# A change to a kernel

A Trainium2 kernel in Tile for eight cores. Each change is traced through the code before it is run; then its result is given, and at the end why.

## The inputs

From the reference program:

~~~python
D_MODEL = 1024
BATCH = 1
SEQ = 256
DEPTH = 2
N_META = 16
PREFIX = 128
BLOCK_Q = 128
N_EVEN = (DEPTH + 1) // 2
N_ODD = DEPTH // 2
POOL_WINDOWS = (2, 4, 8, 16)
N_POOL = len(POOL_WINDOWS)
POOL_GROUP = D_MODEL // 8
POOL_WIDTH = N_POOL * POOL_GROUP
DIFF_HEADS = 4
DIFF_QK_DIM = D_MODEL // 16
DIFF_V_DIM = 2 * DIFF_QK_DIM
DIFF_QK_WIDTH = DIFF_HEADS * 2 * DIFF_QK_DIM
DIFF_WIDTH = DIFF_HEADS * DIFF_V_DIM
EVEN_IN = POOL_WIDTH + 2 * DIFF_QK_WIDTH + DIFF_WIDTH
EVEN_MIX = POOL_WIDTH + DIFF_WIDTH
GLA_HEADS = 4
GLA_DK = D_MODEL // 2 // GLA_HEADS
GLA_DV = D_MODEL // GLA_HEADS
GLA_RANK = 16
GLA_TAU = 16.0
GLA_CHUNK = 64
ODD_IN = 2 * GLA_HEADS * GLA_DK + 2 * GLA_HEADS * GLA_DV + GLA_RANK
N_EXPERTS = 16
N_GROUPS = 4
EXPERTS_PER_GROUP = N_EXPERTS // N_GROUPS
TOP_K = 2
D_EXPERT = 512
ALPHA = (2.0 * DEPTH) ** 0.25
BETA = (8.0 * DEPTH) ** -0.25
kernel_name = 'hybrid_pool_diffattn_gla_groupmoe_deepnorm'
~~~

The reference program's inputs, by name, type and shape, before any split over the cores:

~~~text
x: bfloat16 [1, 256, 1024]
meta: bfloat16 [16, 1024]
even_w_in: bfloat16 [1, 1024, 2048]
pool_w: bfloat16 [1, 4, 128, 128]
pool_scale: bfloat16 [1, 512]
diff_lq1: bfloat16 [1, 64]
diff_lk1: bfloat16 [1, 64]
diff_lq2: bfloat16 [1, 64]
diff_lk2: bfloat16 [1, 64]
diff_subln: bfloat16 [1, 128]
even_w_out: bfloat16 [1, 1024, 1024]
odd_w_in: bfloat16 [1, 1024, 3088]
gla_gate_w2: bfloat16 [1, 16, 512]
gla_gate_b: bfloat16 [1, 512]
gla_head_norm: bfloat16 [1, 256]
odd_w_out: bfloat16 [1, 1024, 1024]
ln_mix_g: bfloat16 [2, 1024]
ln_mix_b: bfloat16 [2, 1024]
ln_ffn_g: bfloat16 [2, 1024]
ln_ffn_b: bfloat16 [2, 1024]
router_w: bfloat16 [1024, 16]
router_bias: bfloat16 [16]
moe_w_gate: bfloat16 [2, 16, 1024, 512]
moe_w_up: bfloat16 [2, 16, 1024, 512]
moe_w_down: bfloat16 [2, 16, 512, 1024]
~~~

## The kernel

This version passes the check below. Parts that the changes do not touch are left out, as marked.

~~~python
import numpy as np
from concourse import mybir
import concourse.bass as bass
F32 = mybir.dt.float32
BF = mybir.dt.bfloat16
HF = mybir.dt.float16
BF_NP = mybir.dt.np(BF)
AF = mybir.ActivationFunctionType
OP = mybir.AluOpType
AX = mybir.AxisListType
GROUPS = [list(range(8))]
ALPHA = 4.0 ** 0.25
NT = 272
TILES = ((0, 16), (16, 128), (144, 128))
CAP = 64
BAND = ((0, 32, 272), (16, 160, 0), (144, 272, 144))
def input_shard_spec():
    quad = ("core_a", "core_b")
    full = ("core_a", "core_b", "hbm")
    return {
        "moe_w_gate": (None, full, None, None),
        "moe_w_up": (None, full, None, None),
# ... lines 23 to 29 left out
def _constants():
# ... lines 31 to 36 left out
    iota1 = np.broadcast_to(np.arange(1, CAP + 1)[None, :], (128, CAP))
    cst = np.concatenate([ident, neg, ustrict, tri, iota1], axis=1).astype(BF_NP)
    pool = np.zeros((4, 128, 304))
    invc = np.zeros((4, 17))
    for g, w in enumerate((2, 4, 8, 16)):
        cnt = np.minimum(t + 1, w)
        a = np.where((t[:, None] <= t[None, :]) & (t[:, None] > t[None, :] - w), 1.0, 0.0)
        a = a - np.diag(cnt)
        invc[g] = 1.0 / cnt[:17]
        for i, (lo, n) in enumerate(TILES):
            c0, c1, o = BAND[i]
            pool[g, :n, o : o + c1 - c0] = a[lo : lo + n, c0:c1]
# ... lines 49 to 54 left out
def kernel(tc, ins, outs):
# ... lines 56 to 62 left out
    V, S, T, GP, SP = nc.vector, nc.scalar, nc.tensor, nc.gpsimd, nc.sync
    ET = mybir.EngineType
    SYNC = mybir.DependencyInfo(mybir.DependencyClass.Sync, mybir.DependencyReason.SCHED_ONLY)
    NOSYNC = mybir.DependencyInfo(mybir.DependencyClass.NoSync, mybir.DependencyReason.SCHED_ONLY)
    def after(dma, gate):
        tc.add_manual_dep(dma.ins, gate.ins.name, SYNC, reason="pace the weight loads")
    from contextlib import ExitStack
    with ExitStack() as es:
        es.enter_context(nc.allow_non_contiguous_dma(reason="small strided loads"))
        es.enter_context(tc.manual_schedule(engines={ET.PE, ET.Activation, ET.DVE, ET.SP}))
        sb = es.enter_context(tc.sbuf_pool(name="sb", bufs=1))
        ps = es.enter_context(tc.psum_pool(name="ps", bufs=1))
        def st(shape, dt, name, tag=None):
            return sb.tile(shape, dt, name=name, tag=tag or name)
        n_ps = [0]
        def pt(shape, dt, tag):
            n_ps[0] += 1
            return ps.tile(shape, dt, name=f"{tag}_{n_ps[0]}", tag=tag, bufs={"a": 4, "b": 4}[tag])
        zer = st([128, 512], BF, "zer")
        V.memset(zer[:], 0.0)
        def warm(n, tag="a"):
            w_ps = pt([128, 512], F32, tag)
            for _ in range(n):
                T.matmul(w_ps[:], lhsT=zer[:, 0:128], rhs=zer[:], start=True, stop=True)
        kT = st([66, NT], HF, "kT")
        qT = st([66, NT], HF, "qT")
        GP.memset(qT[64:66, :], 1.0)
        kl = st([66, NT], HF, "kl")
        ql = st([66, NT], HF, "ql")
        GP.memset(ql[64:66, :], 0.0)
        GP.memset(kl[64:66, :], 0.0)
        pT = st([128, 3, 2, NT], HF, "pT")
        xt = st([128, 2, 1024], BF, "xt")
# ... lines 96 to 112 left out
        for i in range(2):
            S.dma_start(out=wA[:, :, 64 * i : 64 * i + 64], in_=wa_src[:, :, 1 + i, bass.ds(pid_a * 64, 64)])
        rwb = st([8, 128, 16], BF, "rwb", tag="rwb")
        S.dma_start(out=rwb[:], in_=ins["router_w"].rearrange("(k p) e -> k p e", p=128))
        S.preload_act_table_set("natural_log_exp_and_others")
        SP.dma_start(out=kT[64:66, :], in_=kaug_d[bass.ds(hid, 1), :, :].rearrange("a b c -> (a b) c"))
        for i in range(2):
            SP.dma_start(out=wA[:, :, 128 + 128 * i : 256 + 128 * i], in_=wa_src[:, :, 3 * i, bass.ds(hid * 128, 128)])
        AT = st([128, 304], BF, "AT")
        SP.dma_start(out=AT[:], in_=pool_d[bass.ds(hid, 1)].rearrange("a p t -> p (a t)"))
        invc = st([128, 17], F32, "invc")
        SP.dma_start(out=invc[:], in_=invc_d[bass.ds(hid, 1), :].to_broadcast([128, 17]))
        xo = st([34, 1024], BF, "xo")
        SP.dma_start(out=xo[0:32, :], in_=ins["x"][0, bass.ds(pid * 32, 32), :])
# ... lines 127 to 129 left out
        lamv = st([1, 4, 64], BF, "lamv")
        for i, nm in enumerate(("diff_lq1", "diff_lk1", "diff_lq2", "diff_lk2")):
            GP.dma_start(out=lamv[0:1, i, :], in_=ins[nm][:, :])
        pw = st([128, 128], BF, "pw")
        SP.dma_start(out=pw[:], in_=ins["pool_w"][0, 0])
        vecs = st([68, 128], BF, "vecs")
        for i, nm in enumerate(("pool_scale", "gla_gate_b", "gla_head_norm", "diff_subln")):
            GP.dma_start(out=vecs[64 + i : 65 + i, :], in_=ins[nm][:, :])
        for i, nm in enumerate(("ln_mix_g", "ln_mix_b", "ln_ffn_g", "ln_ffn_b")):
            GP.dma_start(out=vecs[16 * i : 16 * i + 16, :], in_=ins[nm].rearrange("l (k p) -> (l k) p", p=128))
        rbias = st([34, 16], BF, "rbias")
        wo, wg, wu, wd = {}, {}, {}, {}
# ... lines 142 to 146 left out
        def fold_a():
            g_ps = pt([16, 8, 128], BF, "a")
            for k in range(8):
                T.transpose(g_ps[:, k, :], wB[:, k, 512:528], ident)
            return g_ps
        def fold_b():
            for i in range(2):
                f_ps = pt([128, 4, 128], F32, "b")
                for k in range(4):
                    T.matmul(f_ps[:, k, :], lhsT=wgT[:, 4 * i + k, :], rhs=gw2[:], start=True, stop=True)
                S.copy(wgf[:, 4 * i : 4 * i + 4, :], f_ps[:])
        def load(dst, src, gate, pieces):
            for ix in pieces:
                d = SP.dma_start(out=dst[ix], in_=src[ix])
                if gate is not None:
                    after(d, gate)
        ALL = slice(None)
        def load_wo(l, ks=range(8), gate=None):
            if l not in wo:
                wo[l] = st([128, 8, 1024], BF, f"wo{l}", tag="wo")
            src = ins[("even_w_out", "odd_w_out")[l]][0].rearrange("(k p) c -> p k c", p=128)
            load(wo[l], src, gate, [(ALL, k) for k in ks])
        def alloc_moe(l):
            for e in range(2):
                for d_, nm in ((wg, "moe_w_gate"), (wu, "moe_w_up")):
                    d_[l, e] = st([128, 8, 512], BF, f"{nm}_{l}{e}", tag=f"{nm}_{l if d_ is wg else 0}{e}")
                wd[l, e] = st([128, 4, 1024], BF, f"wd_{l}{e}", tag=f"moe_w_gate_0{e}" if l else f"wd_0{e}")
        def load_gu(l, which, gate=None):
            for w, e, fh, kh in which:
                nm = ("moe_w_gate", "moe_w_up")[w]
                load((wg, wu)[w][l, e], ins[nm][l, e].rearrange("(k p) f -> p k f", p=128), gate, [(ALL, slice(4 * kh, 4 * kh + 4), slice(256 * fh, 256 * fh + 256))])
        def load_d(l, gate=None):
            for kh in range(2):
                for half in range(2):
                    for e in range(2):
                        load(wd[l, e], ins["moe_w_down"][l, e].rearrange("(k p) f -> p k f", p=128), gate, [(ALL, slice(2 * kh, 2 * kh + 2), slice(512 * half, 512 * half + 512))])
        def load_wB(gate, cols):
            srcs = {
                "g": (512, 16, 3072),
                "q": (0, 128, bass.ds(hid * 128, 128)),
                "k": (128, 128, bass.ds(hid * 128 + 512, 128)),
                "v": (256, 128, bass.ds(pid * 128 + 1024, 128)),
                "r": (384, 128, bass.ds(pid * 128 + 2048, 128)),
            }
            for c in cols:
                o, n, sl = srcs[c]
                if c == "g":
                    sl = slice(sl, sl + n)
                    after(SP.dma_start(out=gw2[:], in_=ins["gla_gate_w2"][0]), gate)
                for kh in (slice(0, 4), slice(4, 8)):
                    after(SP.dma_start(out=wB[:, kh, o : o + n], in_=wb_src[:, kh, sl]), gate)
        F0 = [(w, e, 0, kh) for w in range(2) for e in range(2) for kh in range(2)]
        F1 = [(w, e, 1, kh) for w in range(2) for e in range(2) for kh in range(2)]
        load_wo(0)
        SP.dma_start(out=cst[:, 256 : 512 + CAP], in_=cst_d[:, 256 : 512 + CAP])
        SP.dma_start(out=rbias[:], in_=ins["router_bias"][:].unsqueeze(0).to_broadcast([34, 16]))
        alloc_moe(0)
        ones = st([128, 128], BF, "ones")
        GP.memset(ones[:], 1.0)
        onesm = st([128, 128], BF, "onesm")
        GP.memset(onesm[:], 1.0 / 1024.0)
        avgf = st([128, 128], F32, "avgf")
        GP.memset(avgf[:], 1.0 / 1024.0)
        one_f = st([1, 128], F32, "one_f")
        GP.memset(one_f[:], 1.0)
        epsc = st([128, 2], F32, "epsc")
        GP.memset(epsc[:, 0:1], 1e-5)
        GP.memset(epsc[:, 1:2], 1e-6)
        kk = st([128, 4, NT], HF, "kk")
        cw = [st([128, 3, 4], HF, f"cw{l}") for l in range(2)]
        for l in range(2):
            GP.memset(cw[l][:], 0.0)
        vec = st([128, 68], F32, "vec")
        ln_g = {("mix", l): vec[:, 8 * l : 8 * l + 8] for l in range(2)}
        ln_b = {("mix", l): vec[:, 16 + 8 * l : 24 + 8 * l] for l in range(2)}
        ln_g.update({("ffn", l): vec[:, 32 + 8 * l : 40 + 8 * l] for l in range(2)})
        ln_b.update({("ffn", l): vec[:, 48 + 8 * l : 56 + 8 * l] for l in range(2)})
        pscale, gbias, hnorm = vec[:, 64:65], vec[:, 65:66], vec[:, 66:67]
        subln = st([128, 1], F32, "subln")
        nlam = st([128, 1], F32, "nlam")
        rw = st([128, 8, 16], F32, "rw")
        trih = st([16, 16], HF, "trih")
        iotah = st([128, CAP], HF, "iotah")
        trix = st([128, 256], BF, "trix")
        GP.memset(trix[:, 128:256], 1.0)
        def small_vectors():
            vec_ps = pt([128, 68], BF, "a")
            T.transpose(vec_ps[:], vecs[:], ident[0:68, 0:68])
            V.tensor_copy(vec[:], vec_ps[:])
        GP.memset(pT[:, 0], 0.0)
        lamp = st([1, 2, 64], F32, "lamp")
        GP.tensor_tensor(out=lamp[:], in0=lamv[:, 0:4:2, :], in1=lamv[:, 1:4:2, :], op=OP.mult)
        lams = st([1, 2], F32, "lams")
        lame = st([1, 2], F32, "lame")
        nlam1 = st([1, 1], F32, "nlam1")
        def lambda_bcast():
            GP.tensor_scalar(nlam1[:], lame[:, 0:1], -1.0, -0.2, op0=OP.mult, op1=OP.add)
            GP.tensor_tensor(out=nlam1[:], in0=lame[:, 1:2], in1=nlam1[:], op=OP.add)
            lam_ps = pt([128, 1], F32, "b")
            T.matmul(lam_ps[:], lhsT=one_f[:], rhs=nlam1[:], start=True, stop=True)
            return lam_ps
        xT = st([128, 8, NT], BF, "xT")
        warm(7)
        for i in range(2):
            for hh in range(2):
                xp = pt([128, 4, 128], BF, "a")
                for kq in range(4):
                    k = 4 * hh + kq
                    T.transpose(xp[:, kq, :], xt[:, i, k * 128 : (k + 1) * 128], ident)
                lo = TILES[1 + i][0]
                (V.tensor_copy if hh == 0 else S.copy)(xT[:, 4 * hh : 4 * hh + 4, lo : lo + 128], xp[:])
        xmp = pt([128, 8, 16], BF, "b")
        for k in range(8):
# ... lines 260 to 267 left out
        S.copy(kT[0:64, :], k0_ps[64:128, :])
        V.scalar_tensor_tensor(out=ql[0:64, :], in0=q0_ps[:], scalar=0.125, in1=qT[0:64, :], op0=OP.mult, op1=OP.subtract)
        V.tensor_tensor(kl[0:64, :], k0_ps[64:128, :], kT[0:64, :], op=OP.subtract)
        uv = st([128, 3, 256], HF, "uv")
        uvl = st([128, 3, 256], HF, "uvl")
        def uv_proj(i):
            lo, n = TILES[i]
            uv_ps = pt([128, 256], F32, "b")
            for k in range(8):
                T.matmul(uv_ps[:], lhsT=xT[:, k, lo : lo + 128], rhs=wA[:, k, 128:384], start=k == 0, stop=k == 7)
            uv_pss[i] = uv_ps
        def uv_out(i):
            uv_ps = uv_pss[i]
            S.copy(uv[:, i, :], uv_ps[:])
            V.tensor_tensor(uvl[:, i, :], uv_ps[:], uv[:, i, :], op=OP.subtract)
        uv_pss = {}
        def to_owner(eng_copy, dst, src):
            eng_copy(dst[:, :, 0:32], src[:, 16:NT].rearrange("p (s q) -> p s q", s=8))
            eng_copy(dst[:, :, 32:34], src[:, 0:16].rearrange("p (s q) -> p s q", s=8))
        pe, pb, pl, sm, nm_ = {}, {}, {}, {}, {}
        s_pss = {}
        def scores(i, part):
            lo, n = TILES[i]
            hi = lo + n
            if part == 0:
                s_ps = s_pss[i] = pt([128, NT], F32, "a")
                T.matmul(s_ps[:, 0:hi], lhsT=qT[:, lo : lo + 128], rhs=kT[:, 0:hi], start=True, stop=False)
                T.matmul(s_ps[:n, lo:hi], lhsT=ident[:, :n], rhs=negm[:, :n], start=False, stop=False)
                return
            s_ps = s_pss[i]
            T.matmul(s_ps[:, 0:hi], lhsT=ql[:, lo : lo + 128], rhs=kT[:, 0:hi], start=False, stop=False)
            T.matmul(s_ps[:, 0:hi], lhsT=qT[:, lo : lo + 128], rhs=kl[:, 0:hi], start=False, stop=True)
        def soft_a(i):
            lo, n = TILES[i]
            hi = lo + n
            nm_[i] = st([128, 1], F32, f"nm{i}")
            V.tensor_reduce(out=nm_[i][:n], in_=s_pss[i][:n, 0:hi], axis=AX.X, op=OP.max, negate=True)
            pe[i] = st([128, NT], F32, f"pe{i}")
            sm[i] = st([128, 1], F32, f"sm{i}")
            S.activation(pe[i][:n, 0:hi], s_pss[i][:n, 0:hi], AF.Exp, bias=nm_[i][:n], accum_out=sm[i][:n])
        def soft_b(i):
            lo, n = TILES[i]
            hi = lo + n
            pb[i] = st([128, NT], HF, f"pb{i}")
            S.activation(pb[i][:n, 0:hi], pe[i][:n, 0:hi], AF.Copy, scale=sm[i][:n])
            pl[i] = st([128, NT], HF, f"pl{i}")
            V.scalar_tensor_tensor(out=pl[i][:n, 0:hi], in0=pe[i][:n, 0:hi], scalar=sm[i][:n], in1=pb[i][:n, 0:hi], op0=OP.mult, op1=OP.subtract)
        def p_transpose(i, j, src_, dst_):
            lo, n = TILES[i]
            klo, kn = TILES[j]
            T.transpose(dst_[:kn, lo : lo + n], src_[i][:n, klo : klo + kn], identh[:n, :n])
        for part in range(2):
            for i in (2, 1, 0):
                scores(i, part)
        uv_proj(2)
        uv_proj(1)
# ... lines 324 to 334 left out
        def d_mm(i, first, last):
            c0, c1, o = BAND[i]
            for h_, w_ in enumerate((uv, uvl)):
                T.matmul(d_ps[:, c0:c1], lhsT=w_[:, i, 0:128], rhs=AT[:, o : o + c1 - c0], start=first and h_ == 0, stop=last and h_ == 1, skip_group_check=True)
        for i, j in ((2, 2), (2, 1), (1, 1), (2, 0), (1, 0), (0, 0)):
            for hl, src_ in enumerate((pb, pl)):
                p_transpose(i, j, src_, pt_ps[j][:, hl])
        d_mm(2, True, False)
        d_mm(1, False, False)
        d_mm(0, False, True)
        d32 = st([128, NT], F32, "d32")
        dh = st([128, NT], HF, "dh")
        dl = st([128, NT], HF, "dl")
        V.tensor_copy(pT[:, 1, :, 16:NT], pt_ps[1][:, :, 16:NT])
        S.copy(pT[:, 2, :, 144:NT], pt_ps[2][:, :, 144:NT])
        S.copy(pT[0:16, 0], pt_ps[0][0:16])
        V.tensor_scalar(d32[:, 16:NT], d_ps[:, 16:NT], invc[:, 16:17], None, op0=OP.mult)
        V.tensor_tensor(d32[:, 0:16], d_ps[:, 0:16], invc[:, 0:16], op=OP.mult)
        V.tensor_reduce(out=lams[:], in_=lamp[:], axis=AX.X, op=OP.add)
        o_ps = pt([128, NT], F32, "b")
        n_mm = 0
        for j in (1, 2, 0):
            klo = TILES[j][0]
            if j == 0:
                small_vectors()
            for v_, hl in ((uv, 0), (uvl, 0), (uv, 1)):
                T.matmul(o_ps[:, klo:NT], lhsT=v_[:, j, 128:256], rhs=pT[:, j, hl, klo:NT], start=n_mm == 0, stop=n_mm == 8, skip_group_check=True)
                n_mm += 1
        S.copy(dh[:], d32[:])
        S.activation(lame[:], lams[:], AF.Exp)
        V.tensor_tensor(dl[:], d32[:], dh[:], op=OP.subtract)
        yp_ps = pt([128, NT], F32, "a")
        T.matmul(yp_ps[:], lhsT=pw[:], rhs=dh[:], start=True, stop=False)
        rw_ps = pt([128, 16, 8], BF, "a")
        def rw_transposes(es_):
            for e in es_:
                T.transpose(rw_ps[:, e, :], rwb[:, :, e], ident[0:8, 0:8])
        rw_transposes(range(8))
        T.matmul(yp_ps[:], lhsT=pw[:], rhs=dl[:], start=False, stop=True)
        rw_transposes(range(8, 16))
        lam_ps = lambda_bcast()
        GP.memset(kk[:], 0.0)
        osend = st([128, 8, 34], F32, "osend")
        o_gates = []
        to_owner(lambda o, i: o_gates.append(S.copy(o, i)), osend, o_ps)
        S.copy(nlam[:], lam_ps[:])
        ysend = st([128, 8, 34], F32, "ysend")
        y_gates = []
        to_owner(lambda o, i: y_gates.append(V.tensor_scalar(o, i, pscale, None, op0=OP.mult)), ysend, yp_ps)
        V.tensor_scalar(subln[:], vec[:, 67:68], 0.8, None, op0=OP.mult)
        load_gu(0, F0[:1], o_gates[0])
        load_gu(0, F0[1:] + F1[:6], y_gates[1])
        n_cc = [0]
        def last_trigger():
            return next(i for i in reversed(list(nc.cur_bb.bb.instructions)) if "Trigger" in str(i.opcode))
        def exchange(pairs, behind=None):
            n_cc[0] += 1
            if behind is not None:
                tc.hold_ready_signals(GROUPS, behind, stream=f"x{n_cc[0]}")
            with tc.collective(replica_groups=GROUPS, shared_outs=[p[0][:] for p in pairs], sems=1, stream=f"x{n_cc[0]}") as cc:
                (recv,) = cc.sems
                inc = 0
                for _, dst, src, kw in pairs:
                    inc += cc.remote_dma_broadcast_einops(dst, src, remote_sem=recv, **kw)
                cc.wait_inc(recv, inc, acquire=[p[0][:] for p in pairs])
        grw, rb = {}, {}
        def router_weights(l):
            gk, bk = (t[("mix", l)].unsqueeze(2).to_broadcast([128, 8, 16]) for t in (ln_g, ln_b))
            grw[l] = st([128, 8, 16], F32, f"grw{l}", tag=("dh", "dl")[l])
            brw = st([128, 8, 16], F32, f"brw{l}", tag="pl1")
            V.tensor_tensor(grw[l][:], rw[:], gk, op=OP.mult)
            V.tensor_tensor(brw[:], rw[:], bk, op=OP.mult)
            gb_ps = pt([128, 2, 16], F32, "a")
            for i, t in enumerate((grw[l], brw)):
                for k in range(8):
                    T.matmul(gb_ps[:, i, :], lhsT=avgf[:], rhs=t[:, k, :], start=i == 0 and k == 0, stop=k == 7, skip_group_check=True)
            V.tensor_tensor(grw[l][:], grw[l][:], gb_ps[:, 0, :].unsqueeze(1).to_broadcast([128, 8, 16]), op=OP.subtract)
            V.tensor_scalar(grw[l][:], grw[l][:], 8.0, None, op0=OP.mult)
            rb[l] = st([34, 16], F32, f"rb{l}")
            V.tensor_scalar(rb[l][:], gb_ps[0:34, 1, :], 1024.0, None, op0=OP.mult)
        A2A = dict(rearrange="R p S f -> S p R f")
        yrecv = st([128, 8, 34], F32, "yrecv")
        orecv = st([128, 8, 34], F32, "orecv")
        exchange([(orecv, orecv[:], osend[:], A2A)])
        exchange([(yrecv, yrecv[:], ysend[:], A2A)])
        xo_ps = pt([128, 8, 34], BF, "a")
        for k in range(8):
            T.transpose(xo_ps[:, k, :], xo[:, k * 128 : (k + 1) * 128], ident[0:34, 0:34])
        xoT = st([128, 8, 34], BF, "xoT")
        V.tensor_copy(xoT[:], xo_ps[:])
        warm(4)
        mixin0 = st([128, 8, 2, 34], HF, "mixin0")
        ov = orecv[:].rearrange("p (h m) t -> p h m t", m=2)
        od = st([128, 4, 34], F32, "od")
        V.scalar_tensor_tensor(out=od[:], in0=ov[:, :, 1, :], scalar=nlam[:], in1=ov[:, :, 0, :], op0=OP.mult, op1=OP.add)
        V.tensor_copy(rw[:], rw_ps[:].rearrange("p e k -> p k e"))
        V.tensor_copy(trih[:], tri[0:16, 0:16])
        V.tensor_copy(iotah[:], iota1)
        V.tensor_copy(trix[:, 0:128], tri)
        ods = st([128, 4, 34], F32, "ods")
        osq = st([128, 4, 34], BF, "osq")
        S.activation(osq[:], od[:], AF.Square)
        oss = pt([128, 136], F32, "a")
        T.matmul(oss[:], lhsT=ones[:], rhs=osq[:].rearrange("p h t -> p (h t)"), start=True, stop=True)
        orl = st([128, 136], F32, "orl")
        S.copy(mixin0[:, 0:4, 0, :], yrecv[:, 0:8:2, :])
        V.tensor_tensor(mixin0[:, 0:4, 1, :], yrecv[:, 0:8:2, :], mixin0[:, 0:4, 0, :], op=OP.subtract)
        V.tensor_scalar(ods[:], od[:], subln[:], None, op0=OP.mult)
        S.activation(orl[:], oss[:], AF.Ln, bias=epsc[:, 1:2], scale=1.0 / 128.0)
        S.activation(orl[:], orl[:], AF.Exp, scale=-0.5)
        orl4 = orl[:].rearrange("p (h t) -> p h t", h=4)
        V.tensor_tensor(mixin0[:, 4:8, 0, :], ods[:], orl4, op=OP.mult)
        for l in range(2):
            router_weights(l)
        yat = st([128, 4, 34], F32, "yat")
        V.tensor_tensor(yat[:], ods[:], orl4, op=OP.mult)
        V.tensor_tensor(mixin0[:, 4:8, 1, :], yat[:], mixin0[:, 4:8, 0, :], op=OP.subtract)
        def out_proj(w, mixin, first, parts):
            mix = [pt([128, 4, parts, 34], F32, "b") for _ in range(2)]
            for ks in (first, [k for k in range(8) if k not in first]):
                for m in range(8):
                    for k in ks:
                        T.matmul(mix[m // 4][:, m % 4], lhsT=w[:, k, m * 128 : (m + 1) * 128], rhs=mixin[:, k], start=k == first[0] and m % 4 == 0, stop=ks is not first and k == ks[-1], skip_group_check=True)
            return mix
        h2_gate = [None]
        def layer_norm(key, mix, hres, tag, dt=HF):
            r32 = st([128, 8, 34], F32, f"r32{tag}", tag="r32")
            rs = st([128, 2, 8, 34], BF, f"rs{tag}", tag="rs")
            for i in range(2):
                sl = slice(4 * i, 4 * i + 4)
                V.scalar_tensor_tensor(out=r32[:, sl], in0=hres[:, sl], scalar=ALPHA, in1=mix[i][:, :, 0], op0=OP.mult, op1=OP.add)
                if mix[i].shape[2] == 2:
                    V.tensor_tensor(r32[:, sl], r32[:, sl], mix[i][:, :, 1], op=OP.add)
                S.activation(rs[:, 1, sl], r32[:, sl], AF.Square)
                V.tensor_copy(rs[:, 0, sl], r32[:, sl])
            warm({"a": 4, "b": 2, "c": 2, "d": 2}[tag])
            sps = pt([128, 2, 34], F32, "a")
            mps = pt([128, 34], F32, "a")
            for kh in (range(4), range(4, 8)):
                for k in kh:
                    T.matmul(sps[:], lhsT=onesm[:], rhs=rs[:, :, k, :], start=k == 0, stop=k == 7)
                for k in kh:
                    T.matmul(mps[:], lhsT=onesm[:], rhs=rs[:, 0, k, :], start=k == 0, stop=k == 7)
            musq = st([128, 34], F32, f"musq{tag}", tag="musq")
            mu = mps[:]
            var = st([128, 34], F32, f"var{tag}", tag="var")
            S.activation(musq[:], sps[:, 0, :], AF.Square)
            bh = [128, 4, 34]
            hs = (slice(0, 4), slice(4, 8))
            c32 = st([128, 8, 34], F32, f"c32{tag}", tag="osend")
            cen = lambda sl: V.tensor_tensor(c32[:, sl], r32[:, sl], mu.unsqueeze(1).to_broadcast(bh), op=OP.subtract)
            if tag in "ac":
                l = key[1]
                lg = pt([34, 16], F32, "a")
                for k in range(8):
                    T.matmul(lg[:], lhsT=r32[:, k, :], rhs=grw[l][:, k, :], start=k == 0, stop=k == 7)
            cen(hs[0])
            V.tensor_tensor(var[:], sps[:, 1, :], musq[:], op=OP.subtract)
            V.tensor_scalar(var[:], var[:], 0.0, None, op0=OP.max)
            S.activation(var[:], var[:], AF.Ln, bias=epsc[:, 0:1])
            S.activation(var[:], var[:], AF.Exp, scale=-0.5)
            cen(hs[1])
            if tag == "b":
                fold_b()
            h32 = st([128, 8, 34], F32, f"h32{tag}", tag=f"h32{int(tag in 'ac')}")
            hb = st([128, 8, 34], dt, f"hb{tag}", tag="hb")
            def step(i, out_, src_, op):
                sl = slice(4 * i, 4 * i + 4)
                return V.tensor_tensor(out_[:, sl], c32[:, sl], src_(sl).to_broadcast(bh), op=op)
            gain = (c32, lambda sl: ln_g[key][:, sl].unsqueeze(2), OP.mult)
            scale = (c32, lambda sl: var[:].unsqueeze(1), OP.mult)
            shift = (hb, lambda sl: ln_b[key][:, sl].unsqueeze(2), OP.add)
            step(0, *gain)
            step(1, *gain)
            route = None
            if tag in "ac":
                lgs = st([34, 16], F32, f"lgs{l}", tag="lgs")
                V.tensor_copy(lgs[:], lg[:])
                warm(3, "b")
                rt = pt([34, 1], F32, "a")
                T.matmul(rt[:], lhsT=var[:], rhs=avgf[:, 0:1], start=True, stop=True)
                warm(2, "b")
                step(0, *scale)
                V.scalar_tensor_tensor(out=lgs[:], in0=lgs[:], scalar=rt[:], in1=rb[l][:], op0=OP.mult, op1=OP.add)
                route = router_a(lgs, l)
            else:
                warm({"b": 6, "d": 8}[tag], "b")
                step(0, *scale)
            step(1, *scale)
            step(0, *shift)
            h2_gate[0] = step(1, *shift)
            finish = lambda: V.tensor_tensor(h32[:], c32[:], ln_b[key].unsqueeze(2).to_broadcast([128, 8, 34]), op=OP.add)
            if tag == "b":
                finish()
            return h32, hb, route, finish
        def to_rows(hb, dt=HF, n=2):
            kn = 8 // n
            tps = [pt([34, 128 * kn], dt, "a") for _ in range(n)]
            for k in range(8):
                T.transpose(tps[k // kn][:, (k % kn) * 128 : (k % kn + 1) * 128], hb[:, k, :], ident if dt is BF else identh[:])
            return tps
        def router_a(lg, l):
            nmx = st([34, 1], F32, f"rnm{l}", tag="rnm")
            V.tensor_reduce(out=nmx[:], in_=lg[:], axis=AX.X, op=OP.max, negate=True)
            p, sm = st([34, 16], F32, f"rp{l}", tag="rp"), st([34, 1], F32, f"rsm{l}", tag="rsm")
            S.activation(p[:], lg[:], AF.Exp, bias=nmx[:], accum_out=sm[:])
            return p, sm
        def router_b(p, sm, l):
            def s(shape, nm):
                return st([34] + shape, F32, f"{nm}{l}", tag=nm)
            sel = s([16], "rsel")
            V.scalar_tensor_tensor(out=sel[:], in0=rbias[:], scalar=sm[:], in1=p[:], op0=OP.mult, op1=OP.add)
            pr = s([3, 16], "rpr")
            sg = sel[:].rearrange("p (g a) -> p g a", g=4)
            s4 = sel[:].rearrange("p (g a b) -> p g a b", g=4, a=2)
            def pv(x):
                return pr[:, x, :].rearrange("p (g a b) -> p g a b", g=4, a=2)
            bc2 = [34, 4, 2, 2]
            V.tensor_tensor(pv(0), s4[:, :, :, 0:1].to_broadcast(bc2), s4[:, :, :, 1:2].to_broadcast(bc2), op=OP.add)
            V.tensor_tensor(pv(1), s4[:, :, 0:1, :].to_broadcast(bc2), s4[:, :, 1:2, :].to_broadcast(bc2), op=OP.add)
            V.tensor_tensor(pr[:, 2, :].rearrange("p (g a) -> p g a", g=4), sg, sg[:, :, ::-1], op=OP.add)
            gm = s([1], "rgm")
            V.tensor_reduce(out=gm[:], in_=pr[:].rearrange("p t e -> p (t e)"), axis=AX.X, op=OP.max)
            best = s([16], "rbest")
            V.tensor_reduce(out=best[:], in_=pr[:].rearrange("p t e -> p e t"), axis=AX.X, op=OP.max)
            w, ws = s([16], "rw_"), s([1], "rws")
            V.scalar_tensor_tensor(out=w[:], in0=best[:], scalar=gm[:], in1=p[:], op0=OP.is_ge, op1=OP.mult, accum_out=ws[:])
            V.reciprocal(ws[:], ws[:])
            comb = st([34, 8, 4], HF, f"rcomb{l}", tag="rcomb")
            V.tensor_scalar(comb[:, :, 2:4], best[:].rearrange("p (s e) -> p s e", s=8), gm[:], None, op0=OP.is_ge)
            gate = V.tensor_scalar(comb[:, :, 0:2], w[:].rearrange("p (s e) -> p s e", s=8), ws[:], None, op0=OP.mult)
            if l == 0:
                load_gu(0, F1[6:], gate)
                load_d(0, gate)
                load_wB(gate, "gkv")
            else:
                load_d(1, gate)
            return comb
        hxs = {}
        def alloc_hx(l):
            hxs[l] = [st([128, 3, 512 + 16 * i], HF, f"hx{l}{i}", tag=f"hx{i}") for i in range(2)]
            for i in range(2):
                GP.memset(hxs[l][i][:, 2, :], 0.0)
        alloc_hx(0)
        def moe(l, hb, route, finish, behind=None):
            tps = to_rows(hb)
            rows = [st([34, 512 + 16 * i], HF, f"rows{l}{i}", tag=f"rows{i}") for i in range(2)]
            warm(8)
            hx = hxs[l]
            S.copy(rows[0][:], tps[0][:])
# ... lines 585 to 587 left out
            def send_rows(i):
                    exchange([
                    (hx[i], hx[i][:, 0:2, :], rows[i][0:32, :], dict(repeat="R (q f) d -> S (R q) f d", sizes=dict(f=2))),
                    (hx[i], hx[i][0:16, 2, :], rows[i][32:34, :], dict(repeat="R q d -> S (R q) d")),
                ], behind)
# ... lines 593 to 601 left out
            for b in range(3):
                for a in range(b + 1):
                    T.matmul(pos[:, b, :], lhsT=ones[:] if a < b else ustr, rhs=cw[l][:, a, 2:4], start=a == 0, stop=a == b)
            v = st([128, 3, 2], HF, f"v{l}", tag="v")
            V.scalar_tensor_tensor(out=v[:], in0=pos[:], scalar=1.0, in1=cw[l][:, :, 2:4], op0=OP.add, op1=OP.mult)
            P = st([128, 3, 2, CAP], HF, f"P{l}", tag="P")
            for a in range(3):
                V.tensor_tensor(P[:, a], iotah[:].unsqueeze(1).to_broadcast([128, 2, CAP]), v[:, a, :].unsqueeze(2).to_broadcast([128, 2, CAP]), op=OP.is_equal)
            Pw = st([128, 3, 2, CAP], HF, f"Pw{l}", tag="Pw")
            ovf = st([128, 8, 34], HF, f"ovf{l}", tag="ovf")
            GP.memset(ovf[:], 0.0)
            acc = st([128, 8, 8, 34], HF, f"acc{l}", tag="rwb")
            orv = st([128, 8, 272], HF, f"orv{l}", tag="wA")
            xg = st([128, 8, 2 * CAP], HF, f"xg{l}", tag="xg")
            warm(2)
            xg_ps = [pt([128, 2, 128], F32, "b") for _ in range(4)]
            for fh in range(2):
                for a in range(3):
                    for k in range(4 * fh, 4 * fh + 4):
                        T.matmul(xg_ps[k // 2][:, k % 2, :], lhsT=hx[k // 4][:, a, (k % 4) * 128 : (k % 4 + 1) * 128], rhs=P[:, a], start=a == 0 and k % 2 == 0, stop=a == 2 and k % 2 == 1, skip_group_check=True)
            for qt in range(4):
                (V.tensor_copy if qt % 2 == 0 else S.copy)(xg[:, qt * 2 : qt * 2 + 2, :], xg_ps[qt][:])
            V.tensor_tensor(Pw[:], P[:], cw[l][:, :, 0:2].unsqueeze(3).to_broadcast([128, 3, 2, CAP]), op=OP.mult)
            tot = pt([128, 16], F32, "a")
            for a in range(3):
# ... lines 627 to 630 left out
            for fh in range(2):
                g_ps = pt([128, 2, 128], F32, "b")
                u_ps = pt([128, 2, 128], F32, "b")
                for w, dst in ((wg, g_ps), (wu, u_ps)):
                    for k in range(8):
                        for m in range(2):
                            for e in range(2):
                                f0 = 256 * fh + 128 * m
                                T.matmul(dst[:, m, e * 64 : e * 64 + 64], lhsT=w[l, e][:, k, f0 : f0 + 128], rhs=xg[:, k, e * 64 : e * 64 + 64], start=k == m == e == 0, stop=k == 7 and m == e == 1, skip_group_check=True)
                S.activation(sg[:, fh], g_ps[:], AF.Silu)
                V.tensor_tensor(actT[:, 2 * fh : 2 * fh + 2, :], sg[:, fh], u_ps[:], op=OP.mult)
                if fh == 0:
                    for a in range(3):
                        n = 16 if a == 2 else 128
                        T.transpose(pwt_ps[:, a, 0:n], Pw[:n, a].rearrange("p e s -> p (e s)"), identh[:n, :n])
                    PwT = st([128, 8, 34], HF, f"PwT{l}", tag="PwT")
# ... lines 647 to 649 left out
            cmax = st([1, 1], mybir.dt.int32, f"cmax{l}", tag="cmax")
            V.tensor_reduce(out=cmax[:], in_=tot[0:1, :], axis=AX.X, op=OP.max)
            y = st([128, 1024], HF, f"y{l}", tag="y")
            y_pss = [pt([128, 256], F32, "b") for _ in range(4)]
# ... lines 654 to 658 left out
            for qt in range(4):
                (V.tensor_copy if qt % 2 == 0 else S.copy)(y[:, qt * 256 : qt * 256 + 256], y_pss[qt][:])
            msend = [st([128, 8, 2, 34], HF, f"msend{l}{i}", tag=f"msend{i}") for i in range(4)]
            mrecv = [st([128, 8, 68], HF, f"mrecv{l}{i}") for i in range(4)]
            for k in range(8):
                sc = pt([128, 8, 34], F32, "b")
                T.matmul(sc[:], lhsT=y[:, k * 128 : (k + 1) * 128], rhs=PwT[:], start=True, stop=True)
                i = k // 2
                gate = (V.tensor_copy if k % 2 == 0 else S.copy)(msend[i][:, :, k % 2, :], sc[:])
                if k % 2 == 1:
                    exchange([(mrecv[i], mrecv[i][:], msend[i][:].rearrange("p s k t -> p s (k t)"), A2A)])
            last_send = last_trigger().name
            reads, (most,) = nc.values_load_multi_w_load_instructions(cmax[0:1, 0:1], engines=[ET.PE, ET.DVE, ET.Activation, ET.Pool, ET.SP])
            for rd in reads:
                if rd.ins.engine == ET.Pool:
                    tc.add_manual_dep(rd.ins, last_send, NOSYNC, reason="the last exchange goes first")
            with tc.If(most > CAP):
                sgf = sg[:].rearrange("p a b c -> p (a b c)")
                GP.memset(acc[:], 0.0)
                with tc.For_i(0, (NT + CAP - 1) // CAP - 1, 1):
                    V.tensor_scalar(v[:], v[:], -float(CAP), None, op0=OP.add)
                    for a in range(3):
                        V.tensor_tensor(P[:, a], iotah[:].unsqueeze(1).to_broadcast([128, 2, CAP]), v[:, a, :].unsqueeze(2).to_broadcast([128, 2, CAP]), op=OP.is_equal)
                    V.tensor_tensor(Pw[:], P[:], cw[l][:, :, 0:2].unsqueeze(3).to_broadcast([128, 3, 2, CAP]), op=OP.mult)
                    for q in range(4):
                        x_ps = pt([128, 2, 128], F32, "b")
                        for k in (2 * q, 2 * q + 1):
                            for a in range(3):
                                T.matmul(x_ps[:, k % 2, :], lhsT=hx[k // 4][:, a, (k % 4) * 128 : (k % 4 + 1) * 128], rhs=P[:, a], start=a == 0 and k % 2 == 0, stop=a == 2 and k % 2 == 1, skip_group_check=True)
                        V.tensor_copy(xg[:, 2 * q : 2 * q + 2, :], x_ps[:])
                    gu = [pt([128, 512], F32, "b") for _ in range(2)]
# ... lines 690 to 700 left out
                    for a in range(3):
                        n = 16 if a == 2 else 128
                        T.transpose(w_ps[:, a, 0:n], Pw[:n, a].rearrange("p e s -> p (e s)"), identh[:n, :n])
                    for f in range(2):
# ... lines 705 to 712 left out
                    for k in range(8):
                        s_ps = pt([128, 8, 34], F32, "b")
                        T.matmul(s_ps[:], lhsT=y[:, k * 128 : (k + 1) * 128], rhs=PwT[:], start=True, stop=True)
                        V.tensor_tensor(acc[:, :, k, :], acc[:, :, k, :], s_ps[:], op=OP.add)
                exchange([(orv, orv[:], acc[:].rearrange("p s k t -> p s (k t)"), A2A)])
                V.tensor_reduce(out=sgf[:, 0:272], in_=orv[:].rearrange("p r f -> p f r"), axis=AX.X, op=OP.add)
                V.tensor_copy(ovf[:].rearrange("p k t -> p (k t)"), sgf[:, 0:272])
            if l == 1:
                branch = list(nc.cur_bb.bb.instructions)[-1]
                reset = GP.remote_dma_hostgen_rebase()
                tc.add_manual_dep(reset.ins, branch.name, NOSYNC, reason="after the branch")
            if l == 0:
# ... lines 725 to 729 left out
            if l == 1:
                warm(2)
            red = [pt([128, 4, 1, 34], F32, "a") for _ in range(2)]
            for i in range(4):
                T.matmul(red[i // 2][:, 2 * (i % 2) : 2 * (i % 2) + 2], lhsT=identh[:], rhs=ovf[:, 2 * i : 2 * i + 2, :], start=i % 2 == 0, stop=False, skip_group_check=True)
            for i in range(4):
                for r in range(8):
                    T.matmul(red[i // 2][:, 2 * (i % 2) : 2 * (i % 2) + 2], lhsT=identh[:], rhs=mrecv[i][:, r, :], start=False, stop=i % 2 == 1 and r == 7, skip_group_check=True)
            return red
        mix = out_proj(wo[0], mixin0, [0, 1, 2, 3], 2)
        h1, h1b, *route0 = layer_norm(("mix", 0), mix, xoT[:], "a")
        ffn = moe(0, h1b, *route0)
        h2, h2b, *_ = layer_norm(("ffn", 0), ffn, h1[:], "b")
# ... lines 743 to 746 left out
        halls = [st([128, 8, 136], HF, f"hall{i}", tag=("xT", "pT")[i]) for i in range(2)]
        warm(6)
        for i in range(2):
            exchange([(halls[i], halls[i][:], h2b[:, 4 * i : 4 * i + 4].rearrange("p k t -> p (k t)"), dict(repeat="R p f -> S p R f"))])
        hall_sent = last_trigger()
        def hall(k):
            return halls[k // 4][:, :, (k % 4) * 34 : (k % 4 + 1) * 34]
        def proj(p_, w, ks):
            for k in ks:
                T.matmul(p_[:], lhsT=w(k), rhs=hall(k), start=k == 0, stop=k == 7)
        def w_in(c0):
            return lambda k: wB[:, k, c0 : c0 + 128]
        def natural(dst, src, fx, fm):
            fx(dst[:, 16:NT].rearrange("p (s q) -> p s q", s=8), src[:, :, 0:32])
            fm(dst[:, 0:16].rearrange("p (s q) -> p s q", s=8), src[:, :, 32:34])
# ... lines 762 to 770 left out
        mn = st([128, NT], F32, "mn")
        nat_min = lambda o, i: V.tensor_scalar(o, i, gbias, 0.0, op0=OP.add, op1=OP.min)
        natural(mn, g_o, nat_min, nat_min)
        S.activation(ab[:], ab[:], AF.Exp, scale=-1.0)
# ... lines 775 to 788 left out
        bb = st([128, NT], F32, "bb")
        V.tensor_tensor_scan(out=bb[:], data0=mn[:], data1=ab[:], initial=0.0, op0=OP.add, op1=OP.subtract)
        bb4 = bb[:].rearrange("p (i t) -> p i t", i=4)
        pmid = st([128, 4], F32, "pmid")
        V.tensor_scalar(pmid[:], bb4[:, :, 34], 1.0 / 16.0, None, op0=OP.mult)
        eq = st([128, 4, 68], F32, "eq")
        V.tensor_tensor(eq[:], bb4, bb4[:, :, 34:35].to_broadcast([128, 4, 68]), op=OP.subtract)
        ek = st([128, 4, NT], HF, "ek")
        qd = st([128, NT], HF, "qd")
        isq = 128.0 ** -0.5
        eqf = eq[:].rearrange("p i t -> p (i t)")
        def k_variant(i):
            hi = 68 * (i + 1)
            S.activation(ek[:, i, 0:hi], bb[:, 0:hi], AF.Exp, bias=pmid[:, i : i + 1], scale=-1.0 / 16.0)
            V.scalar_tensor_tensor(out=kk[:, i, 0:hi], in0=ek[:, i, 0:hi], scalar=3000.0, in1=kn_[:, 0:hi], op0=OP.min, op1=OP.mult)
# ... lines 804 to 880 left out
~~~

## The check

Each version is built for the chip and then run in the instruction-level simulator with its race detector on. The run must end, and the outputs must be finite and agree with the reference within bounds. A version can fail by a data race, a semaphore race, a deadlock, NaN or inf, wrong values, a read of memory that it has not written, or a refusal by the build. The simulator fills memory that was never written with NaN and refuses most reads of bytes that still belong to an earlier tile. Tile gives a tile its slot at its first write; tiles of one tag take their slots in the order in which the code first writes them, while other ready work may be reordered; a deadlock over slots is found when the kernel is built. The race detector takes semaphore waits and drains, with what follows from them, as order. Queue order serves between TensorE's matmuls and transposes, except in the row-tile case below; on another engine it does not order a compute instruction's write after an earlier compute instruction's read, whatever the distance. It also counts as data races, when nothing orders them, two engines on one PSUM bank and 32-partition quadrant, reads included; two matmuls from different row tiles of one tiling mode into one bank and quadrant; and two Pool instructions in which different Q7 cores both read or both write the same 16 partitions, the cores being counted from each operand's start partition. A wait on an engine's compute instruction covers its earlier compute instructions. Most reads of SBUF or PSUM bytes last written under another tensor's name are refused, padding included.

## Change 1, to the kernel above

~~~diff
--- before.py
+++ after.py
@@ -207,6 +207,8 @@
         GP.memset(onesm[:], 1.0 / 1024.0)
         avgf = st([128, 128], F32, "avgf")
         GP.memset(avgf[:], 1.0 / 1024.0)
+        c128 = st([128, 1], F32, "c128")
+        GP.memset(c128[:], 1.0 / 128.0)
         one_f = st([1, 128], F32, "one_f")
         GP.memset(one_f[:], 1.0)
         epsc = st([128, 2], F32, "epsc")
@@ -397,21 +399,23 @@
                 for _, dst, src, kw in pairs:
                     inc += cc.remote_dma_broadcast_einops(dst, src, remote_sem=recv, **kw)
                 cc.wait_inc(recv, inc, acquire=[p[0][:] for p in pairs])
-        grw, rb = {}, {}
-        def router_weights(l):
-            gk, bk = (t[("mix", l)].unsqueeze(2).to_broadcast([128, 8, 16]) for t in (ln_g, ln_b))
-            grw[l] = st([128, 8, 16], F32, f"grw{l}", tag=("dh", "dl")[l])
-            brw = st([128, 8, 16], F32, f"brw{l}", tag="pl1")
-            V.tensor_tensor(grw[l][:], rw[:], gk, op=OP.mult)
-            V.tensor_tensor(brw[:], rw[:], bk, op=OP.mult)
-            gb_ps = pt([128, 2, 16], F32, "a")
-            for i, t in enumerate((grw[l], brw)):
-                for k in range(8):
-                    T.matmul(gb_ps[:, i, :], lhsT=avgf[:], rhs=t[:, k, :], start=i == 0 and k == 0, stop=k == 7, skip_group_check=True)
-            V.tensor_tensor(grw[l][:], grw[l][:], gb_ps[:, 0, :].unsqueeze(1).to_broadcast([128, 8, 16]), op=OP.subtract)
-            V.tensor_scalar(grw[l][:], grw[l][:], 8.0, None, op0=OP.mult)
-            rb[l] = st([34, 16], F32, f"rb{l}")
-            V.tensor_scalar(rb[l][:], gb_ps[0:34, 1, :], 1024.0, None, op0=OP.mult)
+        grw, rb = [], []
+        gb_ps = []
+        def router_weights(part):
+            if part == 0:
+                grw.append(st([128, 4, 8, 16], F32, "grw", tag="rwb"))
+                GP.tensor_tensor(out=grw[0][:], in0=rw[:].unsqueeze(1).to_broadcast([128, 4, 8, 16]), in1=vec[:, 0:32].rearrange("p (j k) -> p j k", j=4).unsqueeze(3).to_broadcast([128, 4, 8, 16]), op=OP.mult)
+            elif part == 1:
+                grw.append(st([128, 4, 16], F32, "grws", tag="pl1"))
+                V.tensor_reduce(out=grw[1][:], in_=grw[0][:].rearrange("p j k e -> p j e k"), axis=AX.X, op=OP.add)
+            elif part == 2:
+                gb_ps.append(pt([128, 4, 16], F32, "a"))
+                T.matmul(gb_ps[0][:], lhsT=avgf[:], rhs=grw[1][:], start=True, stop=True)
+            else:
+                rb.append(st([34, 2, 16], F32, "rb"))
+                for l in range(2):
+                    V.tensor_tensor(grw[0][:, l], grw[0][:, l], gb_ps[0][:, l, :].unsqueeze(1).to_broadcast([128, 8, 16]), op=OP.subtract)
+                V.tensor_scalar(rb[0][:], gb_ps[0][0:34, 2:4, :], 1024.0, None, op0=OP.mult)
         A2A = dict(rearrange="R p S f -> S p R f")
         yrecv = st([128, 8, 34], F32, "yrecv")
         orecv = st([128, 8, 34], F32, "orecv")
@@ -428,6 +432,7 @@
         od = st([128, 4, 34], F32, "od")
         V.scalar_tensor_tensor(out=od[:], in0=ov[:, :, 1, :], scalar=nlam[:], in1=ov[:, :, 0, :], op0=OP.mult, op1=OP.add)
         V.tensor_copy(rw[:], rw_ps[:].rearrange("p e k -> p k e"))
+        router_weights(0)
         V.tensor_copy(trih[:], tri[0:16, 0:16])
         V.tensor_copy(iotah[:], iota1)
         V.tensor_copy(trix[:, 0:128], tri)
@@ -444,11 +449,10 @@
         S.activation(orl[:], orl[:], AF.Exp, scale=-0.5)
         orl4 = orl[:].rearrange("p (h t) -> p h t", h=4)
         V.tensor_tensor(mixin0[:, 4:8, 0, :], ods[:], orl4, op=OP.mult)
-        for l in range(2):
-            router_weights(l)
         yat = st([128, 4, 34], F32, "yat")
         V.tensor_tensor(yat[:], ods[:], orl4, op=OP.mult)
         V.tensor_tensor(mixin0[:, 4:8, 1, :], yat[:], mixin0[:, 4:8, 0, :], op=OP.subtract)
+        router_weights(1)
         def out_proj(w, mixin, first, parts):
             mix = [pt([128, 4, parts, 34], F32, "b") for _ in range(2)]
             for ks in (first, [k for k in range(8) if k not in first]):
@@ -467,7 +471,10 @@
                     V.tensor_tensor(r32[:, sl], r32[:, sl], mix[i][:, :, 1], op=OP.add)
                 S.activation(rs[:, 1, sl], r32[:, sl], AF.Square)
                 V.tensor_copy(rs[:, 0, sl], r32[:, sl])
-            warm({"a": 4, "b": 2, "c": 2, "d": 2}[tag])
+            if tag == "a":
+                router_weights(2)
+                router_weights(3)
+            warm({"a": 2, "b": 2, "c": 2, "d": 2}[tag])
             sps = pt([128, 2, 34], F32, "a")
             mps = pt([128, 34], F32, "a")
             for kh in (range(4), range(4, 8)):
@@ -487,7 +494,7 @@
                 l = key[1]
                 lg = pt([34, 16], F32, "a")
                 for k in range(8):
-                    T.matmul(lg[:], lhsT=r32[:, k, :], rhs=grw[l][:, k, :], start=k == 0, stop=k == 7)
+                    T.matmul(lg[:], lhsT=r32[:, k, :], rhs=grw[0][:, l, k, :], start=k == 0, stop=k == 7)
             cen(hs[0])
             V.tensor_tensor(var[:], sps[:, 1, :], musq[:], op=OP.subtract)
             V.tensor_scalar(var[:], var[:], 0.0, None, op0=OP.max)
@@ -512,10 +519,10 @@
                 V.tensor_copy(lgs[:], lg[:])
                 warm(3, "b")
                 rt = pt([34, 1], F32, "a")
-                T.matmul(rt[:], lhsT=var[:], rhs=avgf[:, 0:1], start=True, stop=True)
+                T.matmul(rt[:], lhsT=var[:], rhs=c128[:], start=True, stop=True)
                 warm(2, "b")
                 step(0, *scale)
-                V.scalar_tensor_tensor(out=lgs[:], in0=lgs[:], scalar=rt[:], in1=rb[l][:], op0=OP.mult, op1=OP.add)
+                V.scalar_tensor_tensor(out=lgs[:], in0=lgs[:], scalar=rt[:], in1=rb[0][:, l, :], op0=OP.mult, op1=OP.add)
                 route = router_a(lgs, l)
             else:
                 warm({"b": 6, "d": 8}[tag], "b")
~~~

### Trace

**Step 1. The hunks.**
- Constants: new `c128`, [128,1] F32, own tag, filled by a Pool memset with 1/128.
- `router_weights`: `grw` and `rb` become lists and the work splits into four parts. `grw[0]` is [128,4,8,16] F32 under tag "rwb". `grw[1]` is [128,4,16] F32 under tag "pl1". `gb_ps` is [128,4,16] F32 in PSUM tag "a". `rb[0]` is [34,2,16]. The tags "dh" and "dl" lose their second tenants.
- After `V.tensor_copy(rw[:], ...)`: part 0, on Pool.
- After the mixin0 work: the loop over `l` goes and part 1 runs on Vector.
- `layer_norm`: parts 2 and 3 when tag is "a"; `warm` drops from 4 to 2.
- `lg`: rhs becomes `grw[0][:, l, k, :]`.
- `rt`: rhs becomes `c128[:]`; the following operation reads `rb[0][:, l, :]`.

**Step 2. `c128` and the scaling.** Formerly grw carried `8.0`, and `rt` summed var over 128 partitions times 1/1024, giving rstd/8. Now grw has no 8 and `rt` sums 128 copies of rstd times 1/128, giving rstd. The product is the same. `c128` is written in full, F32 against F32 `var`, and TensorE waits for Pool through tracked data. The output [34,1] matches `var` [128,34] as lhsT. Nothing wrong here.

**Step 3. The packing of j.** `vec[:, 0:32]` read as (j k), j=4, k=8: j=0 is columns 0:8, `ln_g["mix",0]`; j=1 is 8:16, `ln_g["mix",1]`; j=2 is 16:24, `ln_b["mix",0]`; j=3 is 24:32, `ln_b["mix",1]`. Element (j,k,e) is rw[k,e] times vec[8j+k]. The reduce view "p j e k" sums k, and `avgf` with all 128 rows gives sum/1024 on every output partition. Old code accumulated eight matmuls of the same products, so the quantity is equal up to rounding. Part 3 subtracts j=l for l=0,1 and multiplies j=2,3 by 1024 for `rb`. Both indices agree with the reads `grw[0][:, l, k, :]` and `rb[0][:, l, :]`.

**Step 4. Operand legality.** The Pool multiply reads `rw` and `vec`, both SBUF, and writes SBUF, so the PSUM ban on Pool is not met. Patterns have three free dims (4, 8, 16). The Vector subtracts take one PSUM input each (`gb_ps`), within the one-PSUM-input rule the Trainium skill's PSUM page gives. The matmul output is 64 fp32 columns, 256 bytes, inside one 2 KiB bank, with one start and one stop.

**Step 5. Who writes what part 0 reads?** `rw` is written by the `V.tensor_copy` just above; `vec` by `V.tensor_copy(vec[:], vec_ps[:])` in `small_vectors`, called at j==0 of the o_ps loop. Pool reads after a tracked cross-engine wait. Part 1 on Vector reads `grw[0]` after Pool; part 2 on TensorE reads `grw[1]` after Vector; part 3 reads `gb_ps` after TensorE. None of these bytes is unwritten.

**Step 6. Does PSUM tag "a" with four slots block in `layer_norm`?** First-write order is `gb_ps`, the `warm` tile, `sps`, `mps`, then `lg`. The fifth can take the slot of `gb_ps`, whose last readers are the part-3 Vector operations. These stand in the Vector queue before `cen`, and they need only the part-2 matmul, earlier on TensorE. The slot frees, so no cycle arises there.

**Step 7. Tag "pl1".** `pl[1]` was [128,272] HF, 544 bytes; `grws` needs 256. The readers of `pl[1]` are the `p_transpose` calls, all long before part 1. `grws` has one reader, the part-2 matmul, and no printed later tenant. This rotation completes.

**Step 8. Tag "rwb": who holds the slot, in order?** The pool is `sb`, opened with `bufs=1`, and `st` passes no bufs, so the tag has one slot. Printed tenants: `rwb` ([8,128,16] BF, 4096 bytes), now `grw` (2048 bytes), then `acc0` and, for the second layer, `acc1` from `acc = st([128, 8, 8, 34], HF, f"acc{l}", tag="rwb")` (4352 bytes).
- First trip, `rwb` to `grw`: the last readers of `rwb` are `rw_transposes(range(8, 16))`, before the exchanges. Part 0 takes the slot after them. Fine.
- Second trip, `grw` to `acc0`: the first write of `acc0` is `GP.memset(acc[:], 0.0)` inside `with tc.If(most > CAP)` of `moe(0, h1b, *route0)`. It may take the slot only after every accessor of `grw` is done.

**Step 9. When does the last accessor of `grw` run?** The accessors are part 0, part 1, the two subtracts, and `T.matmul(lg[:], ..., rhs=grw[0][:, l, k, :])` in `layer_norm` for every tag in "ac". Tag "a" is called before `moe(0)` with l=0. The "c" call lies in omitted lines, but printed code fixes its place: one `warm` dict has an entry "c", `l = key[1]` selects the layer, `rb` and grw are built for l=1, and `moe` has `if l == 1`. A layer-1 mix norm needs the layer-1 mixing result, computed from `halls`, sent from `h2b`, which is the output of `layer_norm(("ffn", 0), ffn, ...)`, and `ffn` is what `moe(0)` returns.

**Step 10. Can the order turn round?** The chain is: `acc0` memset waits for `grw`'s release; the release waits for the "c" `lg` matmuls; these need `r32` of layer 1, hence `h2b`, hence `red` in `moe(0)`. `red` reads `ovf`, which the same If block writes (`V.tensor_copy(ovf[:]...)`), and the If is scheduled as one unit. So the memset waits on work that itself needs the If finished. The runtime value of `most` does not help, because slots are assigned when the kernel is built. Before the change, grw 1 sat under "dl", which the printed lines give no tenant after it, so "rwb" was free when `acc0` came.

**Step 11. Remaining places.** The freed "dh" and "dl" tags lose tenants only. The shorter `warm` writes an unread tile. `rb` and `c128` add well under 1 KiB. No fault appears in these.

**Step 12. Weighing.** Arithmetic, operands and waits in the new parts hold up. One fault remains, and it is certain on every schedule: `grw` keeps the only "rwb" slot until layer 1's router, while `acc0` must take it inside layer 0's expert block. The forecast is a slot deadlock, found while the kernel is built, ahead of any simulated instruction.

Verdict before the run: it deadlocks (chance of passing: 4 in 100).

### Result

The version deadlocked.

~~~text
concourse.bass_interp.DeadlockException: Deadlock detected!
Tile hx10_1314 (needed by I-1316, InstMemset from kernel.py::584) is waiting for a slot of tag 'hx0' of pool 'sb' (bufs=1); all of that tag's slots are held by hx00_504.
Tile hx11_1315 (needed by I-1317, InstMemset from kernel.py::584) is waiting for a slot of tag 'hx1' of pool 'sb' (bufs=1); all of that tag's slots are held by hx01_505.
Tile ovf1_1742 (needed by I-1743, InstMemset from kernel.py::619) is waiting for a slot of tag 'ovf' of pool 'sb' (bufs=1); all of that tag's slots are held by ovf0_747.
Tile acc0_749 (needed by I-1040, BassTileConditionalBlock from kernel.py::682) is waiting for a slot of tag 'rwb' of pool 'sb' (bufs=1); all of that tag's slots are held by grw_482.
If the tiles on a line above must be live at the same time, raise bufs= for their tag or give some of them another tag.
Core 0, ins I-1191, InstDMACopy from kernel.py::197 deadlocked waiting for instruction I-1040, BassTileConditionalBlock from kernel.py::682 to start in instruction I-1191
Core 0, ins I-1192, InstDMACopy from kernel.py::197 deadlocked waiting for instruction I-1191, InstDMACopy from kernel.py::197 to start in instruction I-1192
Core 0, ins I-1193, InstDMACopy from kernel.py::197 deadlocked waiting for instruction I-1192, InstDMACopy from kernel.py::197 to start in instruction I-1193
Core 0, ins I-1196, InstDMACopy from kernel.py::160 deadlocked waiting for instruction I-1194, InstDMACopy from kernel.py::197 to start in instruction I-1196
Core 0, ins I-1197, InstDMACopy from kernel.py::160 deadlocked waiting for instruction I-1196, InstDMACopy from kernel.py::160 to start in instruction I-1197
Core 0, ins I-1199, InstMatmult from kernel.py::150 deadlocked waiting for instruction I-1040, BassTileConditionalBlock from kernel.py::682 to start in instruction I-1199
[cut]
~~~

## Trying a fix

Step 10 found it: acc0_749, needed by the conditional block I-1040, waits for "rwb", held by grw_482. A repair must end that hold before moe(0). Centred per-layer weights under the former tags "dh" and "dl" do so without adding a 2048-byte slot.

~~~diff
--- before.py
+++ after.py
@@ -400,5 +400,5 @@
                     inc += cc.remote_dma_broadcast_einops(dst, src, remote_sem=recv, **kw)
                 cc.wait_inc(recv, inc, acquire=[p[0][:] for p in pairs])
-        grw, rb = [], []
+        grw, rb, grc = [], [], {}
         gb_ps = []
         def router_weights(part):
@@ -415,5 +415,6 @@
                 rb.append(st([34, 2, 16], F32, "rb"))
                 for l in range(2):
-                    V.tensor_tensor(grw[0][:, l], grw[0][:, l], gb_ps[0][:, l, :].unsqueeze(1).to_broadcast([128, 8, 16]), op=OP.subtract)
+                    grc[l] = st([128, 8, 16], F32, f"grc{l}", tag=("dh", "dl")[l])
+                    V.tensor_tensor(grc[l][:], grw[0][:, l], gb_ps[0][:, l, :].unsqueeze(1).to_broadcast([128, 8, 16]), op=OP.subtract)
                 V.tensor_scalar(rb[0][:], gb_ps[0][0:34, 2:4, :], 1024.0, None, op0=OP.mult)
         A2A = dict(rearrange="R p S f -> S p R f")
@@ -495,5 +496,5 @@
                 lg = pt([34, 16], F32, "a")
                 for k in range(8):
-                    T.matmul(lg[:], lhsT=r32[:, k, :], rhs=grw[0][:, l, k, :], start=k == 0, stop=k == 7)
+                    T.matmul(lg[:], lhsT=r32[:, k, :], rhs=grc[l][:, k, :], start=k == 0, stop=k == 7)
             cen(hs[0])
             V.tensor_tensor(var[:], sps[:, 1, :], musq[:], op=OP.subtract)
~~~

The last accessors of grw become the two subtracts in layer_norm "a", ahead of moe(0), so acc0 gets "rwb". Each grc tile takes 512 bytes inside a 544-byte slot, with the lifetime of the old grw there, and dh and dl are read out long before. No SBUF is added. The remaining risk is a second fault hidden by the build failure, such as in the Pool multiply with its two broadcast inputs; the recount finds none. Chance of passing: 88 in 100.

The patched version passed the check.

The run confirms that acc0 gets "rwb" once the subtracts write to the grc tiles; the patched version was not run on a chip. The patch cures the fault. Ending the hold before `moe(0)` is one repair, not the only one as the forecast says: another tag for `grw` or `acc`, or a second buffer for "rwb", would also end this wait, if SBUF has room. The grc tiles do not have quite the old `grw` lifetime: they are first written later, in `layer_norm` "a", and last read at the same `lg` matmuls. No printed line gives "dh" or "dl" a later tenant; for the lines left out this rests on the run. The patch gives up centring in place and reading both layers' weights from one tile, and keeps the single Pool multiply and the single reduce. The three edits ran together, so none is proven alone. The printed lines show no other place to mend.

## Why change 1 failed

A tile keeps its slot until every accessor is done, which is how Tile releases tiles, and a conditional block is scheduled as one unit, so under a one-slot tag it needs the slot of a tile first written in it before it starts. An accessor that depends on that block's result can therefore never release a slot that the block needs. Before change 1 the printed lines put only `rwb` and `acc` under 'rwb', and each layer's `grw[l]` had another tag, "dh" or "dl".

On a chip. The build stops while the instructions are being ordered, so no program exists and nothing reaches a chip.

The trace in hindsight. The forecast was right, by the right cause. Steps 8 to 10 decided it.

Recounted per partition: `rwb` 4096 bytes, `grw` 2048, `acc0` 4352, `pl1` 544, `grws` 256; all agree.

Step 6's "they need only the part-2 matmul" is too narrow: the subtracts also read `grw[0]`, written by Pool in part 0. Part 2 already follows that through part 1, so its closing stands.

Step 9 rested on left-out lines for the "c" call of `layer_norm`; the wait of `acc0` on `grw` supports that placement. The values and operand closings of steps 2 to 5 were not run in the failing version; the patched version keeps most of those lines and passed.

To carry over. When a change parks a tile under a one-slot tag that has a later tenant, find all the parked tile's accessors across all layers, and check that none of them waits, directly or through other work, for that tenant's first write or, where that write is in a conditional block, for anything in the block.
